# A change to a kernel

A Trainium2 kernel in raw Bass. Each change is traced through the code before it is run; then its result is given, and at the end why.

## The inputs

From the reference program:

~~~python
D_MODEL = 1024
BATCH = 1
SEQ = 1024
DEPTH = 1
CHUNK = 64
GDN_DK = 128
GDN_DV = 128
GDN_HEADS = D_MODEL // GDN_DV
GDN_QK_W = GDN_HEADS * GDN_DK
GDN_V_W = GDN_HEADS * GDN_DV
GDN_CONV = 4
GDN_CONV_W = 2 * GDN_QK_W + GDN_V_W
L2_EPS = 1e-6
RMS_EPS = 1e-6
SWA_HEAD_DIM = 64
SWA_Q_HEADS = D_MODEL // SWA_HEAD_DIM
SWA_KV_HEADS = 2
SWA_GROUP = SWA_Q_HEADS // SWA_KV_HEADS
SWA_Q_W = SWA_Q_HEADS * SWA_HEAD_DIM
SWA_KV_W = SWA_KV_HEADS * SWA_HEAD_DIM
WINDOW = 128
WIN_CHUNKS = WINDOW // CHUNK
N_BUCKETS = 32
MAX_DISTANCE = 128
PROJ_SIZES = (GDN_CONV_W, GDN_V_W, GDN_HEADS, GDN_HEADS, SWA_Q_W, SWA_KV_W, SWA_KV_W, D_MODEL, D_MODEL)
PROJ_WIDTH = sum(PROJ_SIZES)
N_GROUPS = 4
EXPERTS_PER_GROUP = 8
N_EXPERTS = N_GROUPS * EXPERTS_PER_GROUP
TOP_K = 2
EXPERT_FF = D_MODEL // 2
EXPERT_BLOCK = 256
LN_EPS = 1e-5
DEEPNORM_ALPHA = (2 * DEPTH) ** 0.25
DEEPNORM_BETA = (8 * DEPTH) ** -0.25
kernel_name = 'hybrid_gdn_swa_sink_hmoe_deepnorm_block'
~~~

The reference program's inputs, by name, type and shape:

~~~text
x: float32 [1, 1024, 1024]
c: float32 [1, 1024]
ln_in_g: float32 [1024]
ln_in_b: float32 [1024]
rel_bias: float32 [32, 16]
w_ada: float32 [1, 1024, 6144]
b_ada: float32 [1, 6144]
w_in: float32 [1, 1024, 7440]
conv_w: float32 [1, 4, 3072]
a_log: float32 [1, 8]
dt_bias: float32 [1, 8]
gdn_norm_w: float32 [1, 128]
sinks: float32 [1, 16]
w_out: float32 [1, 1024, 1024]
ln1_g: float32 [1, 1024]
ln1_b: float32 [1, 1024]
w_group: float32 [1, 1024, 4]
b_group: float32 [1, 4]
w_router: float32 [1, 1024, 32]
b_router: float32 [1, 32]
w_gate: float32 [1, 32, 1024, 512]
w_up: float32 [1, 32, 1024, 512]
w_down: float32 [1, 32, 512, 1024]
ln2_g: float32 [1, 1024]
ln2_b: float32 [1, 1024]
~~~

## The kernel

This version passes the check below. Parts that the changes do not touch are left out, as marked.

~~~python
from contextlib import ExitStack
import numpy as np
import concourse.bass as bass
from concourse import mybir
F32 = mybir.dt.float32
F16 = mybir.dt.float16
U32 = mybir.dt.uint32
I32 = mybir.dt.int32
ALU = mybir.AluOpType
ACT = mybir.ActivationFunctionType
X = mybir.AxisListType.X
P = 128
D = 1024
T = 1024
KC = D // P
TC = T // P
CHUNK = 64
H = 8
QH = 16
DH = 64
KEYS = 3 * CHUNK
# ... lines 22 to 25 left out
E = 32
FF = 512
NB = 2 * T // P + E
# ... lines 29 to 31 left out
ALPHA = 2.0 ** 0.25
W_SCALE = 64.0
# ... lines 34 to 83 left out
class Steps:
    def __init__(self, eng, sem):
        self.eng, self.sem, self.base, self.n = eng, sem, 0, 0
    def __call__(self, instruction):
        instruction.then_inc(self.sem, 1)
        self.n += 1
    def settle(self):
        self.eng.wait_ge(self.sem, self.base + self.n)
    def loop(self, start, end, per):
        base, n = self.base, self.n
        with self.eng.Fori(start, end) as i:
            self.base = base + n + (i - start) * per
            self.n = 0
            yield i
            assert self.n == per, (self.n, per)
        self.base, self.n = base, n + (end - start) * per
class Memory:
    def __init__(self, nc, ctx):
        self.nc, self.ctx, self.sems = nc, ctx, []
    def sem(self, name):
        self.sems.append(self.nc.alloc_semaphore(name=name))
        return self.sems[-1]
# ... lines 106 to 109 left out
    def sb(self, name, shape, dt=F32, ctx=None):
        return (ctx or self.ctx).enter_context(self.nc.sbuf_tensor(name, shape, dt))
    def const(self, name, rows=P):
# ... lines 113 to 117 left out
def prepare(nc, m, a):
    with ExitStack() as ctx:
# ... lines 120 to 126 left out
        stats = m.sb("ln_stats", [P, TC, 2, 6], ctx=ctx)
        mv = m.sb("ln_mean_var", [P, TC, 2], ctx=ctx)
        rstd = m.sb("ln_rstd", [P, TC], ctx=ctx)
        std = m.sb("ln_std", [P, TC], ctx=ctx)
        eps = m.sb("ln_eps", [P, 1], ctx=ctx)
# ... lines 132 to 135 left out
        u32_ok, hi_ok = m.sem("u_float32_ready"), m.sem("u_high_ready")
# ... lines 137 to 140 left out
        var_ok, std_ok, z_ok, ada_ok = m.sem("var_ready"), m.sem("std_ready"), m.sem("z_ready"), m.sem("ada_ready")
        zt, ut_ok = m.sem("z_transposed"), m.sem("ut_ready")
        dve_p, z_out, ada_out = m.sem("dve_steps_prepare"), m.sem("z_stored"), m.sem("ada_rows_stored")
        ps = m.ps
# ... lines 145 to 151 left out
        block = ctx.enter_context(nc.Block())
# ... lines 153 to 169 left out
        def _(pool):
            for c in range(TC):
                pool.wait_ge(z_ok, c + 1)
                pool.dma_start(z_view[:, c, :], x[:, c, :]).then_inc(z_out, 16)
            for n in range(2 * KC):
                k, cols = n // 2, slice((n % 2) * 512, (n % 2) * 512 + 512)
                pool.wait_ge(hi_ok, n + 1)
                nc.gpsimd.tensor_tensor(m.u[:, 1, k, cols], u32[:, n % 4, :], m.u[:, 0, k, cols], ALU.subtract).then_inc(ut_ok, 1)
            pool.wait_ge(z_out, 16 * TC)
        @block.tensor
        def _(pe):
# ... lines 181 to 198 left out
            def turn(n):
                k, half = n // 2, n % 2
# ... lines 201 to 214 left out
        def _(act):
# ... lines 216 to 223 left out
            def modulate(n):
                k, half = n // 2, n % 2
# ... lines 226 to 230 left out
                nc.scalar.activation(u32[:, n % 4, :], ps[:, 2 + n % 4, :], ACT.Identity,
                                     scale=m.mod[:, 0, k:k + 1], bias=m.mod[:, 1, k:k + 1]).then_inc(u32_ok, 1)
# ... lines 233 to 292 left out
def attention(nc, m, a):
    with ExitStack() as ctx:
# ... lines 295 to 297 left out
        w_in, hi_ok, lo_ok = [m.sem("w_attention_in0"), m.sem("w_attention_in1")], m.sem("w_attention_high"), m.sem("w_attention_low")
# ... lines 299 to 303 left out
        bias = m.sb("bias", [P, QH, KEYS], ctx=ctx)
# ... lines 305 to 317 left out
        zeroed, dve_p, turns = m.sem("attention_zeroed"), m.sem("dve_steps_attention"), m.sem("mask_turns")
        ps, sinks = m.ps, m.small[:, 16:32]
        w = a["w_in"][0].rearrange("(k p) n -> p k n", p=P)
        bias_dram = nc.dram_tensor("bias_scratch", (P, QH, 320), F32, kind="Internal").ap()
        block = ctx.enter_context(nc.Block())
        @block.sync
        def _(sp):
            sp.dma_start(rel[:], a["rel_bias"]).then_inc(rel_in, 16)
            for p in range(5):
                if p >= 2:
                    sp.wait_ge(lo_ok, p - 1)
                sp.dma_start(w_ring[:, p % 2, :, 0:2 * P], w[:, :, QB0 + p * 2 * P:QB0 + (p + 1) * 2 * P]).then_inc(w_in[p % 2], 16)
            sp.dma_start(w_ring[:, 0, :, 2 * P:], w[:, :, BA0:BA0 + 16]).then_inc(w_in[0], 16)
            sp.wait_ge(bias_rows, 1)
            sp.dma_start(bias_dram.rearrange("i h x -> h i x"), rel_rows[:].rearrange("h (o x) -> h o x", o=1).to_broadcast([QH, P, 320])
                         ).then_inc(bias_out, 16)
            sp.wait_ge(bias_out, 16)
            sp.dma_start(bias[:], bass.AP(tensor=bias_dram.tensor, offset=127, ap=[[QH * 320 - 1, P], [320, QH], [1, KEYS]])).then_inc(bias_in, 16)
        @block.tensor
        def _(pe):
            pe.wait_ge(rel_in, 16)
            pe.matmul(ps[0:QH, 7, 0:320], rel[:], m.const("one_hot", BUCKETS), start=True, stop=True).then_inc(bias_mm, 1)
            for n in range(18):
                j, half = n // 2, n % 2
# ... lines 342 to 394 left out
        def _(act):
# ... lines 396 to 403 left out
            for n in range(16):
                j, half = n // 2, n % 2
# ... lines 406 to 408 left out
                nc.scalar.activation(qt[:, j, half * 512:half * 512 + 512], ps[:, n % 4, :], ACT.Identity,
                                     scale=DH ** -0.5 / W_SCALE).then_inc(proj_used, 1)
# ... lines 411 to 435 left out
        def _(dve):
# ... lines 437 to 445 left out
            def split_low(p):
                dve.wait_ge(hi_ok, p + 1)
                if p >= 2:
                    dve.wait_ge(proj_mm, (p - 1) * 4)
                n = WIDE if p == 4 else 2 * P
                nc.vector.scalar_tensor_tensor(w16[:, p % 2, 1, :, 0:n], w_ring[:, p % 2, :, 0:n], W_SCALE, w16[:, p % 2, 0, :, 0:n],
                                               ALU.mult, ALU.subtract).then_inc(lo_ok, 1)
# ... lines 453 to 517 left out
def project(nc, m, a):
    PAIRS, NORMED = 12, 8
    with ExitStack() as ctx:
        w_ring = m.sb("w_qkv_ring", [P, 2, KC, 2 * P], ctx=ctx)
        w16 = m.sb("w_qkv_split", [P, 2, 2, KC, 2 * P], F16, ctx=ctx)
        hi_ok, lo_ok = m.sem("w_qkv_high_ready"), m.sem("w_qkv_low_ready")
        raw = m.sb("conv_in", [P, 2, 4 + T], ctx=ctx)
        acc = m.sb("conv_out", [P, 2, T], ctx=ctx)
        silu = m.sb("qkv_silu", [P, 2, 2, T], ctx=ctx)
# ... lines 527 to 530 left out
        eps = m.sb("norm_eps", [P, 1], ctx=ctx)
        w_in = [m.sem("w_qkv_in0"), m.sem("w_qkv_in1")]
        mm, copied, conv_ok, silu_ok, sq_ok = (m.sem(n) for n in ("qkv_summed", "qkv_copied", "conv_ready", "qkv_silu_ready", "squares_ready"))
        norm_mm, root_ok, unit_ok, zeroed, dve_p = (m.sem(n) for n in ("norms_summed", "norms_ready", "qk_unit_ready", "project_zeroed", "dve_steps_project"))
        stored = [m.sem("qkv_stored0"), m.sem("qkv_stored1")]
        yb_out = m.sem("attention_stored")
        ps = m.ps
        w = a["w_in"][0].rearrange("(k p) n -> p k n", p=P)
        conv = m.vecs[:, VEC_N:].rearrange("p (t n) -> p t n", t=4)
        block = ctx.enter_context(nc.Block())
        @block.sync
        def _(sp):
            def load(p, side):
                sp.dma_start(w_ring[:, side], w[:, :, bass.ds(p * 2 * P, 2 * P)]).then_inc(w_in[side], 16)
            load(0, 0)
            load(1, 1)
            sp.dma_start(m.yb_dram.rearrange("n p t -> p n t"), m.yb[:]).then_inc(yb_out, 16)
            with sp.Fori(1, PAIRS // 2) as i:
                for side in range(2):
                    sp.wait_ge(lo_ok, 2 * i - 1 + side)
                    load(2 * i + side, side)
            sp.wait_ge(yb_out, 16)
# ... lines 553 to 587 left out
        def _(act):
# ... lines 589 to 606 left out
            def roots(p):
# ... lines 608 to 610 left out
                nc.scalar.activation(inv[:].rearrange("p b (h t) -> p (b h) t", h=2), ps[:, 4:8, :], ACT.Sqrt,
                                     bias=eps[:, 0:1]).then_inc(root_ok, 1)
# ... lines 613 to 648 left out
        def _(dve):
# ... lines 650 to 652 left out
            def split_low(p, side):
                dve.wait_ge(hi_ok, p + 1)
                if not isinstance(p, int) or p >= 2:
                    dve.wait_ge(mm, p * 2 - 2)
                nc.vector.scalar_tensor_tensor(w16[:, side, 1], w_ring[:, side], W_SCALE, w16[:, side, 0], ALU.mult, ALU.subtract
                                               ).then_inc(lo_ok, 1)
# ... lines 659 to 689 left out
        def _(pool):
            def store(p, b, source):
                pool.dma_start(m.qkv_dram[bass.ds(p * 2 + b, 1)].rearrange("o p t -> p (o t)"), source).then_inc(stored[b], 16)
# ... lines 693 to 713 left out
def delta_rule(nc, m, a):
    with ExitStack() as ctx:
# ... lines 716 to 731 left out
        S = lambda name: sems[name]
        ps = m.ps
# ... lines 734 to 736 left out
        over = lambda name, k=0: m.const(name)[:, k * P:(k + 1) * P].rearrange("p (o t) -> p o t", o=1).to_broadcast([P, H, P])
        block = ctx.enter_context(nc.Block())
        @block.sync
        def _(sp):
            sp.dma_start(tiles[:], qkv[:, :, 0:P]).then_inc(S("qkv_in"), 16)
            with sp.Fori(1, TC) as c:
                sp.wait_ge(S("tok_mm"), c * 2)
                sp.wait_ge(S("qg_ok"), c)
                sp.dma_start(tiles[:], qkv[:, :, bass.ds(c * P, P)]).then_inc(S("qkv_in"), 16)
# ... lines 746 to 799 left out
                        last = pe.transpose(ps[:, 4 + 2 * i + h // 4, (h % 4) * P:(h % 4 + 1) * P], tiles[:, 16 - 8 * i + h, :], m.const("ident"))
# ... lines 801 to 974 left out
                nc.vector.tensor_tensor(t_[:], cm[:, 0], over("ident"), ALU.add).then_inc(S("t0_ok"), 1)
# ... lines 976 to 1068 left out
def merge(nc, m, a):
    with ExitStack() as ctx:
# ... lines 1071 to 1077 left out
        eps = m.sb("rms_eps", [P, 1], ctx=ctx)
# ... lines 1079 to 1081 left out
        sq_ok, rms_mm, rms_ok, unit_ok, mm, sig_ok, used, merged_ok, dve_p, eps_ok = (m.sem("merge_" + n) for n in (
            "squares", "rms_summed", "rms_ready", "unit_ready", "gates_summed", "sigmoids", "gates_used", "ready", "dve_steps", "eps"))
        turns, hi_ok, lo_ok = m.sem("merge_turns"), m.sem("w_gates_high_ready"), m.sem("w_gates_low_ready")
        ps = m.ps
# ... lines 1086 to 1093 left out
        block = ctx.enter_context(nc.Block())
        @block.sync
        def _(sp):
            def load(n, side):
                for j, first in enumerate((Z0, GA0, GB0)):
                    sp.dma_start(w_ring[:, side, j], w[:, :, bass.ds(n * P + first, P)]).then_inc(w_in[side], 16)
                sp.dma_start(yb[:, side, :], m.yb_dram[bass.ds(n, 1)].rearrange("o p t -> p (o t)")).then_inc(yb_in[side], 16)
# ... lines 1101 to 1184 left out
        def _(dve):
# ... lines 1186 to 1188 left out
            def split_low(i, side):
                dve.wait_ge(hi_ok, 2 * i + side + 1)
                if not isinstance(i, int):
                    dve.wait_ge(mm, i * 6 - 3 + 3 * side)
                nc.vector.scalar_tensor_tensor(w16[:, side, :, 1], w_ring[:, side], W_SCALE, w16[:, side, :, 0], ALU.mult, ALU.subtract
                                               ).then_inc(lo_ok, 1)
            def gated(n, side, i):
# ... lines 1196 to 1203 left out
                dve.wait_ge(used, n + 1)
# ... lines 1205 to 1217 left out
            def split_out_low(q):
                dve.wait_ge(hi_ok, H + q + 1)
                ks = slice(3 * q, min(3 * q + 3, KC))
                nc.vector.scalar_tensor_tensor(m.w_out[:, 1, ks, :], out_piece(q), W_SCALE, m.w_out[:, 0, ks, :], ALU.mult, ALU.subtract
                                               ).then_inc(lo_ok, 1)
# ... lines 1223 to 1233 left out
def mix(nc, m, a):
    with ExitStack() as ctx:
        z = m.sb("z_tile", [P, 2, D], ctx=ctx)
        rows = m.sb("alpha_ln_in_rows", [P, 2, D], ctx=ctx)
        ln1 = m.sb("ln1_rows", [P, 2, D], ctx=ctx)
        second = m.sb("u2_rows_scale_shift", [P, 2, D], ctx=ctx)
        mods = m.sb("gate1_shift2_scale2_rows", [P, 3, D], ctx=ctx)
        part = m.sb("mix_gated", [P, D], ctx=ctx)
        un = m.sb("u2_tile", [P, 2, D], ctx=ctx)
        us = m.sb("u2_tile_split", [P, 2, 2, D], F16, ctx=ctx)
        u2 = m.sb("u2_transposed", [P, 2, KC, P], ctx=ctx)
        stats = m.sb("ln1_stats", [P, 2, 6], ctx=ctx)
        mv = m.sb("ln1_mean_var", [P, 2], ctx=ctx)
        std = m.sb("ln1_std", [P, 1], ctx=ctx)
        rstd = m.sb("ln1_rstd", [P, 1], ctx=ctx)
        eps = m.sb("ln1_eps", [P, 1], ctx=ctx)
        wr = m.sb("w_router", [P, KC, 36], ctx=ctx)
        z_in = [m.sem("mix_z_in0"), m.sem("mix_z_in1")]
# ... lines 1252 to 1259 stand in the diff
        z_view = m.z_dram.rearrange("(c p) d -> p c d", p=P)
        u2_view = m.u2_dram.rearrange("(c p) s d -> p c s d", p=P)
        block = ctx.enter_context(nc.Block())
        @block.sync
        def _(sp):
            sp.dma_start(rows[:, 0, :], a["ln_in_g"].rearrange("(o d) -> o d", o=1).to_broadcast([P, D])).then_inc(rows_in, 16)
            sp.dma_start(rows[:, 1, :], a["ln_in_b"].rearrange("(o d) -> o d", o=1).to_broadcast([P, D])).then_inc(rows_in, 16)
            sp.dma_start(ln1[:, 0, :], a["ln1_g"].to_broadcast([P, D])).then_inc(ln1_in, 16)
            sp.dma_start(ln1[:, 1, :], a["ln1_b"].to_broadcast([P, D])).then_inc(ln1_in, 16)
            for r in range(3):
                sp.dma_start(mods[:, r, :], m.ada_dram[2 + r:3 + r, :].to_broadcast([P, D])).then_inc(ln1_in, 16)
            for c in range(2):
                sp.dma_start(z[:, c, :], z_view[:, c, :]).then_inc(z_in[c], 16)
            sp.dma_start(wr[:, :, 0:GROUPS], a["w_group"][0].rearrange("(k p) n -> p k n", p=P)).then_inc(wr_in, 16)
            sp.dma_start(wr[:, :, GROUPS:], a["w_router"][0].rearrange("(k p) n -> p k n", p=P)).then_inc(wr_in, 16)
            for c in range(TC):
                if c + 2 < TC:
                    sp.wait_ge(z_free, c + 1)
                    sp.dma_start(z[:, c % 2, :], z_view[:, c + 2, :]).then_inc(z_in[c % 2], 16)
                sp.wait_ge(hi_ok, c + 1)
                sp.wait_ge(lo_ok, c + 1)
# ... lines 1281 to 1284 left out
        def _(pe):
            def product(c):
                if c >= 2:
                    pe.wait_ge(used, c - 1)
# ... lines 1289 to 1294 left out
            def turn(c):
                pe.wait_ge(u_ok, c + 1)
# ... lines 1297 to 1316 left out
        def _(act):
            for c in range(TC):
                act.wait_ge(var_ok, c + 1)
                nc.scalar.activation(std[:], mv[:, 1:2], ACT.Sqrt, bias=eps[:, 0:1]).then_inc(std_ok, 1)
                act.wait_ge(u_ok, c + 1)
                if c >= 2:
                    act.wait_ge(stored[c % 2], 16 * (c // 2))
                nc.scalar.activation(us[:, c % 2, 0, :], un[:, c % 2, :], ACT.Identity).then_inc(hi_ok, 1)
                act.wait_ge(zt_mm, c + 1)
# ... lines 1326 to 1348 stand in the diff
            for r in range(2):
# ... lines 1350 to 1363 stand in the diff
                for s in range(2):
                    step(nc.vector.bn_stats(stats[:, s, :], part[:, s * 512:(s + 1) * 512]))
                step.settle()
                nc.vector.bn_aggr(mv[:], stats[:]).then_inc(var_ok, 1)
                dve.wait_ge(std_ok, c + 1)
                step(nc.vector.reciprocal(rstd[:], std[:]))
                step.settle()
                nc.vector.tensor_scalar(m.z1[:, c, :], part[:], mv[:, 0:1], rstd[:, 0:1], ALU.subtract, ALU.mult).then_inc(z1_ok, 1)
                dve.wait_ge(z1_ok, c + 1)
                if c >= 2:
                    dve.wait_ge(zt_mm, c - 1)
                    dve.wait_ge(hi_ok, c - 1)
                step(nc.vector.tensor_tensor(uc, m.z1[:, c, :], second[:, 0, :], ALU.mult))
                step.settle()
# ... lines 1378 to 1383 stand in the diff
def route(nc, m, a):
    with ExitStack() as ctx:
        g4 = m.sb("group_steps", [P, 3, TC, GROUPS], ctx=ctx)
# ... lines 1387 to 1402 left out
        bx = m.sb("block_experts", [P, 2, NB - E], ctx=ctx)
        empty = m.sb("slot_row_or_none", [P, NB], ctx=ctx)
        second = m.sb("slot_second_choice", [P, NB], ctx=ctx)
# ... lines 1406 to 1411 stand in the diff
        gl, el = m.logits[:, :, 0:GROUPS], m.logits[:, :, GROUPS:]
        iota = m.const("iota")
        b3 = lambda ap, n: ap.rearrange("p (c o) -> p c o", o=1).to_broadcast([P, ap.shape[1], n])
        over = lambda ap, n: ap.rearrange("p (o e) -> p o e", o=1).to_broadcast([P, n, ap.shape[1]])
        block = ctx.enter_context(nc.Block())
        @block.sync
        def _(sp):
# ... lines 1419 to 1424 stand in the diff
            pe.matmul(ps[:, 0, 0:TC * E], m.const("before"), e32[:, 5], start=True, stop=False)
            pe.matmul(ps[:, 0, 0:TC * E], m.const("ones"), pre[:, 0:TC, :], start=False, stop=True)
            pe.matmul(ps[:, 1, 0:E], m.const("ones"), pre[:, TC, :], start=True, stop=True).then_inc(rank_mm, 1)
            for n in range(2 * TC):
                pe.wait_ge(pairs, n + 1)
                pe.matmul(ps[:, 2, 0:2 * NB], lhs[:, n % 4, :], rhs[:, n % 4].rearrange("p j b -> p (j b)"),
                          start=(n == 0), stop=(n == 2 * TC - 1)).then_inc(table_mm, 1)
        @block.scalar
        def _(act):
            nc.scalar.activation(m.ident[:], m.const("ident"), ACT.Identity)
            nc.scalar.activation(m.ident16[:], m.const("ident"), ACT.Identity)
            act.wait_ge(gd, 1)
            nc.scalar.activation(g4[:, 2], g4[:, 2], ACT.Exp).then_inc(ex, 1)
            act.wait_ge(sel, 1)
            nc.scalar.activation(v[:, 5], v[:, 4], ACT.Exp).then_inc(ex, 1)
# ... lines 1440 to 1534 left out
def load_piece(m, a, sp, kind, e, q):
    k = 2 if kind == "down" else KC // 2
    sp.dma_start(staged(m, kind, q).rearrange("p (k n) -> p k n", k=k), weight_piece(a, kind, e, q)).then_inc(m.piece_in[kind + str(q)], 16)
def experts(nc, m, a):
    HALF = KC // 2
    with ExitStack() as ctx:
        w16 = m.sb("w_gate_up_split", [P, 2, 2, KC, FF], F16, ctx=ctx)
        wd16 = m.sb("w_down_split", [P, 2, FF // P, D], F16, ctx=ctx)
        idx = m.sb("slot_token_now", [P, 2], U32, ctx=ctx)
        row = m.sb("slot_row_now", [P, 2], U32, ctx=ctx)
        xg = m.sb("gathered", [P, 2, 2, D], F16, ctx=ctx)
        xt = m.sb("gathered_t", [P, 2, 2, KC, P], F16, ctx=ctx)
        sg = m.sb("gate_silu", [P, 2, FF], ctx=ctx)
        hid = m.sb("hidden", [P, 2, FF], ctx=ctx)
# ... lines 1549 to 1558 stand in the diff
        sp_turns, pool_turns = m.sem("moe_sp_turns"), m.sem("moe_pool_turns")
        ps = m.ps
        half16 = lambda b: ps[:, b, :].bitcast(F16)
        TURNS = NB // 2
        LEAST = E // 2
        GU = (2, 4)
        block = ctx.enter_context(nc.Block())
        def split(kind, part, q):
            if kind == "down":
                return wd16[:, part, 2 * q:2 * q + 2, :].rearrange("p k n -> p (k n)")
            return w16[:, KINDS.index(kind), part, q * HALF:(q + 1) * HALF, :].rearrange("p k n -> p (k n)")
        def turns(eng, work):
            for n in range(3):
# ... lines 1572 to 1581 stand in the diff
            t = (s - d) % 2
            return i - (d - s + t) // 2, t
        def exists(i, s, n=0):
            return not isinstance(i, int) or 2 * i + s >= n
        @block.sync
        def _(sp):
            def load(kind, i, s):
                if not exists(i, s):
                    return
                e = sp.value_load(m.blocks[0:1, 0, bass.ds(i * 2 + s, 1)], min_val=0, max_val=E - 1)
                for q in range(2):
                    if exists(i, s, 1):
                        sp.wait_ge(lo_ok[kind + str(q)], i * 2 + s)
                        sp.sem_inc(sp_turns, 1)
                    load_piece(m, a, sp, kind, e, q)
            def work(i):
                for s in range(2):
                    load("down", *back(i, s, 2))
# ... lines 1600 to 1607 stand in the diff
                load("down", j + 1, s)
        @block.gpsimd
        def _(pool):
            def gather(i, s):
                n = i * 2 + s
                if exists(i, s, 2):
                    pool.wait_ge(S("x_turned"), n - 1)
                nc.gpsimd.tensor_copy(idx[:, s:s + 1], m.slot_token[:, bass.ds(n, 1)]).then_inc(S("idx_ready"), 1)
                pool.wait_ge(S("idx_ready"), n + 1)
                pool.sem_inc(pool_turns, 1)
                pool.indirect_dma_start(xg[:, s].rearrange("p h d -> p (h d)"), None, m.u2_dram.rearrange("t h d -> t (h d)"),
                                        bass.IndirectOffsetOnAxis(ap=idx[:, s:s + 1], axis=0), bounds_check=T - 1, oob_is_err=False
                                        ).then_inc(x_in[s], 16)
            def store(i, s):
                if not exists(i, s):
                    return
                n = i * 2 + s
                if exists(i, s, 2):
                    pool.wait_ge(y_stored[s], i * 16)
                nc.gpsimd.tensor_copy(row[:, s:s + 1], m.slot_row[:, bass.ds(n, 1)]).then_inc(S("row_ready"), 1)
                pool.wait_ge(S("row_ready"), n + 1)
                pool.wait_ge(S("y_ready"), n + 1)
# ... lines 1630 to 1662 stand in the diff
            store(j + 1, 1)
            for s in range(2):
# ... lines 1665 to 1667 left out
        def _(pe):
            def turn_x(i, s):
                n = i * 2 + s
                pe.wait_ge(x_in[s], (i + 1) * 16)
                if exists(i, s, 1):
                    pe.wait_ge(S("x_hi"), n)
                    pe.wait_ge(S("x_lo"), n)
# ... lines 1675 to 1678 left out
                last.then_inc(S("x_turned"), 1)
            def product(j, i, s):
                n = i * 2 + s
                if j == 0:
                    pe.wait_ge(S("x_hi"), n + 1)
                    pe.wait_ge(S("x_lo"), n + 1)
                if exists(i, s, 2):
                    pe.wait_ge(S(("hidden_copied", "hidden_summed")[j]), n - 1)
                for q in range(2):
                    pe.wait_ge(lo_ok[KINDS[j] + str(q)], n + 1)
# ... lines 1689 to 1692 left out
                    last.then_inc(used[KINDS[j] + str(q)], 1)
            def turn_h(i, s):
                if not exists(i, s):
                    return
                pe.wait_ge(S("hidden_ready"), i * 2 + s + 1)
# ... lines 1698 to 1702 left out
                last.then_inc(S("hidden_turned"), 1)
            def down(i, s):
# ... lines 1705 to 1707 left out
                pe.wait_ge(S("hidden_copied"), n + 1)
                if exists(i, s, 1):
                    pe.wait_ge(S("y_ready"), n)
# ... lines 1711 to 1718 left out
            def work(i):
                for s in range(2):
                    turn_x(i, s)
                    down(*back(i, s, 2))
                    product(0, i, s)
                    turn_h(*back(i, s, 1))
                    product(1, i, s)
# ... lines 1726 to 1731 left out
        def _(act):
            def split_high(kind, i, s):
# ... lines 1734 to 1736 left out
                for q in "01":
                    act.wait_ge(m.piece_in[kind + q], (n + 1) * 16)
                    if exists(i, s, 1):
                        act.wait_ge(used[kind + q], n)
                    nc.scalar.activation(split(kind, 0, int(q)), staged(m, kind, int(q)), ACT.Identity, scale=W_SCALE).then_inc(hi_ok[kind + q], 1)
            def copy_x(i, s):
                if not exists(i, s):
                    return
                n = i * 2 + s
                act.wait_ge(S("x_turned"), n + 1)
                if exists(i, s, 2):
                    act.wait_ge(used["up1"], n - 1)
                nc.scalar.activation(xt[:, s, 0].rearrange("p k t -> p (k t)"), half16(0), ACT.Identity).then_inc(S("x_hi"), 1)
            def weigh(i, s):
# ... lines 1751 to 1753 left out
                act.wait_ge(used["down1"], n + 1)
                if exists(i, s, 2):
                    act.wait_ge(y_stored[s], i * 16)
                nc.scalar.activation(y[:, s, :].rearrange("p (h n) -> p h n", h=2), ps[:, 6:8, :], ACT.Identity, scale=m.slot_weight[:, bass.ds(n, 1)]
                                     ).then_inc(S("y_ready"), 1)
            def silu(i, s):
# ... lines 1760 to 1762 left out
                act.wait_ge(used["gate1"], n + 1)
                if exists(i, s, 2):
                    act.wait_ge(S("hidden_summed"), n - 1)
                nc.scalar.activation(sg[:, s, :], ps[:, GU[s], :], ACT.Silu, scale=1.0 / W_SCALE).then_inc(S("silu"), 1)
            def hidden_high(i, s):
# ... lines 1768 to 1770 left out
                act.wait_ge(S("hidden_summed"), n + 1)
                if exists(i, s, 2):
                    act.wait_ge(S("hidden_turned"), n - 1)
                nc.scalar.activation(h16[:, s, 0, :], hid[:, s, :], ACT.Identity).then_inc(S("hidden_hi"), 1)
            def copy_hidden(i, s):
                if not exists(i, s):
                    return
                n = i * 2 + s
                act.wait_ge(S("hidden_turned"), n + 1)
                if exists(i, s, 2):
                    act.wait_ge(used["down1"], n - 1)
# ... lines 1782 to 1798 stand in the diff
            copy_hidden(j + 1, 0)
            hidden_high(j + 1, 1)
            split_high("down", j + 1, 1)
            weigh(j + 1, 0)
            copy_hidden(j + 1, 1)
# ... lines 1804 to 1813 stand in the diff
            def copy_x(i, s):
                if not exists(i, s):
                    return
                n = i * 2 + s
                dve.wait_ge(S("x_turned"), n + 1)
                if exists(i, s, 2):
                    dve.wait_ge(used["up1"], n - 1)
                nc.vector.tensor_copy(xt[:, s, 1].rearrange("p k t -> p (k t)"), half16(1)).then_inc(S("x_lo"), 1)
            def hidden(i, s):
                if not exists(i, s):
                    return
                n = i * 2 + s
                dve.wait_ge(S("silu"), n + 1)
# ... lines 1827 to 1909 stand in the diff
            step(nc.vector.memset(eps[:], LN_EPS))
# ... lines 1911 to 1938 stand in the diff
                if c >= 1:
                    scalars(c - 1)
                if c >= 2:
                    scale(c - 2)
            scale(TC - 1)
def build(nc, a, out):
    with ExitStack() as ctx:
        m = Memory(nc, ctx)
        m.ps = ctx.enter_context(nc.psum_tensor("ps", [P, 8, 512], F32))
        m.ident = m.sb("identity", [P, P])
        m.ident16 = m.sb("identity_float16", [P, P], F16)
        m.u = m.sb("u_transposed", [P, 2, KC, T], F16)
        m.blocks = m.sb("block_table", [1, 3, NB], I32)
# ... lines 1952 to 1954 left out
        m.qkv_dram = nc.dram_tensor("qkv_scratch", (24, P, T), F32, kind="Internal").ap()
        m.yb_dram = nc.dram_tensor("attention_scratch", (KC, P, T), F32, kind="Internal").ap()
        m.ada_dram = nc.dram_tensor("ada_scratch", (6, D), F32, kind="Internal").ap()
# ... lines 1958 to 1963 stand in the diff
            m.vecs = m.sb("vector_columns", [P, VEC_N + 96], ctx=mid)
            m.small = m.sb("small_rows", [P, 72], ctx=mid)
# ... lines 1966 to 1968 left out
            with ExitStack() as early:
                prepare(nc, m, a)
                m.ba = m.sb("beta_and_decay_logits", [P, TC, 16], ctx=early)
                with ExitStack() as yb_ctx:
# ... lines 1973 to 1977 left out
                m.reuse_sems()
                m.w_out = m.sb("w_out_split", [P, 2, KC, D], F16, ctx=early)
# ... lines 1980 to 1985 stand in the diff
        m.reuse_sems()
        experts(nc, m, a)
        late.close()
        combine(nc, m, a, out)
ARGS = ["x", "w_ada", "w_in", "w_out", "w_gate", "w_up", "w_down", "rel_bias", "w_group", "w_router",
        "ln_in_g", "ln_in_b", "ln1_g", "ln1_b", "ln2_g", "ln2_b"]
# ... lines 1992 to 2009 left out
~~~

## The check

Each version is built for the chip and then run in the instruction-level simulator with its race detector on. The run must end, and the outputs must be finite and agree with the reference within bounds. A version can fail by a data race, a semaphore race, a deadlock, NaN or inf, wrong values, a read of memory that it has not written, or a refusal by the build. The simulator fills memory that was never written with NaN and refuses most reads of bytes that still belong to an earlier tile. The race detector takes semaphore waits and drains, with what follows from them, as order. Queue order serves between TensorE's matmuls and transposes, except in the row-tile case below; on another engine it does not order a compute instruction's write after an earlier compute instruction's read, whatever the distance. It also counts as data races, when nothing orders them, two engines on one PSUM bank and 32-partition quadrant, reads included; two matmuls from different row tiles of one tiling mode into one bank and quadrant; and two Pool instructions in which different Q7 cores both read or both write the same 16 partitions, the cores being counted from each operand's start partition. A wait on an engine's compute instruction covers its earlier compute instructions. Most reads of SBUF or PSUM bytes last written under another tensor's name are refused, padding included.

## Change 1, to the kernel above

~~~diff
--- before.py
+++ after.py
@@ -1252,8 +1252,8 @@
         rows_in, wr_in, mm, used, var_ok, std_ok, z1_ok, zt_mm, u2_ok, log_mm, dve_p, alpha_ok = (m.sem("mix_" + n) for n in (
             "rows_in", "w_router_in", "summed", "used", "var_ready", "std_ready", "z1_ready", "u2_turned", "u2_turned_copied", "logits_summed",
             "dve_steps", "logits_ready"))
-        ln1_in, rows_ok, za_ok, z_free, u_ok, hi_ok, lo_ok, pool_p = (m.sem("mix_" + n) for n in (
-            "ln1_rows_in", "rows_scaled", "z_scaled", "z_used", "u2_ready", "u2_high_ready", "u2_low_ready", "pool_steps"))
+        ln1_in, z_free, u_ok, hi_ok, lo_ok = (m.sem("mix_" + n) for n in (
+            "ln1_rows_in", "z_used", "u2_ready", "u2_high_ready", "u2_low_ready"))
         stored = [m.sem("mix_u2_stored0"), m.sem("mix_u2_stored1")]
         ps = m.ps
         merged = m.o[:].rearrange("p h t -> p (h t)").bitcast(F16).rearrange("p (h s t) -> p h s t", h=H, s=2)
@@ -1326,23 +1326,12 @@
                 if c >= 2:
                     act.wait_ge(log_mm, c - 1)
                 nc.scalar.activation(u2[:, c % 2].rearrange("p (h k) t -> p h (k t)", h=2), ps[:, 4:6, :], ACT.Identity).then_inc(u2_ok, 1)
-        @block.gpsimd
-        def _(pool):
-            step = Steps(pool, pool_p)
-            def scaled(c):
-                pool.wait_ge(z_in[c % 2], 16 * (c // 2 + 1))
-                step(nc.gpsimd.tensor_tensor(z[:, c % 2, :], z[:, c % 2, :], rows[:, 0, :], ALU.mult))
-                step.settle()
-                nc.gpsimd.tensor_tensor(z[:, c % 2, :], z[:, c % 2, :], rows[:, 1, :], ALU.add).then_inc(za_ok, 1)
-            pool.wait_ge(rows_ok, 1)
-            for c in range(TC):
-                scaled(c)
         @block.vector
         def _(dve):
             step = Steps(dve, dve_p)
             step(nc.vector.memset(eps[:], LN_EPS))
             dve.wait_ge(rows_in, 32)
-            nc.vector.tensor_scalar(rows[:], rows[:], ALPHA, None, ALU.mult).then_inc(rows_ok, 1)
+            step(nc.vector.tensor_scalar(rows[:], rows[:], ALPHA, None, ALU.mult))
             dve.wait_ge(ln1_in, 80)
             step(nc.vector.tensor_scalar(mods[:, 2, :], mods[:, 2, :], 1.0, None, ALU.add))
             step.settle()
@@ -1350,14 +1339,23 @@
                 step(nc.vector.tensor_tensor(second[:, r, :], ln1[:, r, :], mods[:, 2, :], ALU.mult))
             step.settle()
             step(nc.vector.tensor_tensor(second[:, 1, :], second[:, 1, :], mods[:, 1, :], ALU.add))
+            step(nc.vector.tensor_scalar(ln1[:], ln1[:], ALPHA, None, ALU.mult))
             step.settle()
+            def scaled(c):
+                zc = z[:, c % 2, :]
+                dve.wait_ge(z_in[c % 2], 16 * (c // 2 + 1))
+                step(nc.vector.tensor_tensor(zc, zc, rows[:, 0, :], ALU.mult))
+                step.settle()
+                step(nc.vector.tensor_tensor(zc, zc, rows[:, 1, :], ALU.add))
+                step.settle()
             for c in range(TC):
                 zc, uc = z[:, c % 2, :], un[:, c % 2, :]
+                if c == 0:
+                    scaled(c)
                 dve.wait_ge(mm, c + 1)
                 nc.vector.scalar_tensor_tensor(part[:].rearrange("p (h t) -> p h t", h=2), ps[:, 2 * (c % 2):2 * (c % 2) + 2, :], 1.0 / W_SCALE,
                                                mods[:, 0, :].rearrange("p (h t) -> p h t", h=2), ALU.mult, ALU.mult).then_inc(used, 1)
                 dve.wait_ge(used, c + 1)
-                dve.wait_ge(za_ok, c + 1)
                 step(nc.vector.tensor_tensor(part[:], zc, part[:], ALU.add))
                 step.settle()
                 dve.sem_inc(z_free, 1)
@@ -1378,6 +1376,11 @@
                 nc.vector.tensor_tensor(uc, uc, second[:, 1, :], ALU.add).then_inc(u_ok, 1)
                 dve.wait_ge(hi_ok, c + 1)
                 nc.vector.tensor_tensor(us[:, c % 2, 1, :], uc, us[:, c % 2, 0, :], ALU.subtract).then_inc(lo_ok, 1)
+                step(nc.vector.tensor_tensor(m.z1[:, c, :], m.z1[:, c, :], ln1[:, 0, :], ALU.mult))
+                step.settle()
+                step(nc.vector.tensor_tensor(m.z1[:, c, :], m.z1[:, c, :], ln1[:, 1, :], ALU.add))
+                if c + 1 < TC:
+                    scaled(c + 1)
             dve.wait_ge(log_mm, TC)
             nc.vector.tensor_tensor(m.logits[:], ps[:, 6, 0:TC * 36].rearrange("p (c n) -> p c n", c=TC),
                                     m.small[:, 32:68].rearrange("p (o n) -> p o n", o=1).to_broadcast([P, TC, 36]), ALU.add).then_inc(alpha_ok, 1)
@@ -1406,6 +1409,7 @@
         turns_used = m.sb("turns_in_use", [1, 1], ctx=ctx)
         lhs = m.sb("slot_one_hot", [P, 4, P], ctx=ctx)
         rhs = m.sb("block_one_hot", [P, 4, 2, NB], ctx=ctx)
+        tail_in = m.sem("tail_rows_in")
         gd, sel, ok, rank_mm, table_mm, pairs, dve_p, ex = (m.sem("route_" + n) for n in (
             "group_difference", "difference", "ok", "ranks_summed", "tables_summed", "pairs", "dve_steps", "exps"))
         ps = m.ps
@@ -1419,6 +1423,10 @@
             for kind in KINDS[0:2]:
                 for q in range(2):
                     load_piece(m, a, sp, kind, 0, q)
+            sp.dma_start(m.tail_rows[:, 0, :], a["ln2_g"].to_broadcast([P, D])).then_inc(tail_in, 16)
+            sp.dma_start(m.tail_rows[:, 1, :], a["ln2_b"].to_broadcast([P, D])).then_inc(tail_in, 16)
+            sp.dma_start(m.tail_rows[:, 2, :], m.ada_dram[5:6, :].to_broadcast([P, D])).then_inc(tail_in, 16)
+            sp.wait_ge(tail_in, 48)
         @block.tensor
         def _(pe):
             pe.wait_ge(ok, 1)
@@ -1549,10 +1557,8 @@
         h16 = m.sb("hidden_split", [P, 2, 2, FF], F16, ctx=ctx)
         ht = m.sb("hidden_t", [P, 2, 2, FF // P, P], F16, ctx=ctx)
         y = m.sb("block_output", [P, 2, D], ctx=ctx)
-        ln1 = m.sb("alpha_ln1_rows", [P, 2, D], ctx=ctx)
         hi_ok, lo_ok, used = ({n: m.sem(f"moe_{n}_{what}") for n in PIECES} for what in ("high", "low", "used"))
-        names = ("cleared idx_ready row_ready x_turned x_hi x_lo silu hidden_summed hidden_hi hidden_ready hidden_turned hidden_copied y_ready "
-                 "ln1_in residual").split()
+        names = ("cleared idx_ready row_ready x_turned x_hi x_lo silu hidden_summed hidden_hi hidden_ready hidden_turned hidden_copied y_ready").split()
         sems = {n: m.sem(f"moe_{n}") for n in names}
         S = lambda n: sems[n]
         y_stored, x_in = [m.sem("moe_y_stored0"), m.sem("moe_y_stored1")], [m.sem("moe_x_in0"), m.sem("moe_x_in1")]
@@ -1572,10 +1578,13 @@
                 work(n)
             with eng.Fori(3, LEAST) as i:
                 work(i)
-            with eng.Fori(LEAST, TURNS) as i:
-                go = eng.value_load(m.blocks[0:1, 1, bass.ds(i * 2, 1)], min_val=0, max_val=1)
+            def more(i):
+                go = eng.value_load(m.blocks[0:1, 1, i * 2:i * 2 + 1], min_val=0, max_val=1)
                 with eng.If(go > 0):
                     work(i)
+                    if i + 1 < TURNS:
+                        more(i + 1)
+            more(LEAST)
         def before_last(eng):
             return eng.value_load(m.blocks[0:1, 2, 1:2], min_val=LEAST - 2, max_val=TURNS - 2)
         def back(i, s, d):
@@ -1600,8 +1609,6 @@
                     if exists(i, s, 1):
                         load("gate", i, s)
                         load("up", i, s)
-            sp.dma_start(ln1[:, 0, :], a["ln1_g"].to_broadcast([P, D])).then_inc(S("ln1_in"), 16)
-            sp.dma_start(ln1[:, 1, :], a["ln1_b"].to_broadcast([P, D])).then_inc(S("ln1_in"), 16)
             turns(sp, work)
             j = before_last(sp)
             for s in range(2):
@@ -1630,33 +1637,12 @@
                 pool.sem_inc(pool_turns, 1)
                 pool.indirect_dma_start(m.y_dram, bass.IndirectOffsetOnAxis(ap=row[:, s:s + 1], axis=0), y[:, s, :], None,
                                         bounds_check=2 * T - 1, oob_is_err=False).then_inc(y_stored[s], 16)
-            def residual(i):
-                width = D // LEAST
-                cols = bass.ds(i * width, width)
-                if isinstance(i, int) and i == 0:
-                    pool.wait_ge(S("ln1_in"), 32)
-                    nc.gpsimd.tensor_scalar(ln1[:], ln1[:], ALPHA, None, ALU.mult).then_inc(S("residual"), 1)
-                    pool.wait_ge(S("residual"), 1)
-                over = lambda r: ln1[:, r, cols].rearrange("p (o w) -> p o w", o=1).to_broadcast([P, TC, width])
-                nc.gpsimd.tensor_tensor(m.z1[:, :, cols], m.z1[:, :, cols], over(0), ALU.mult).then_inc(S("residual"), 1)
-                pool.wait_ge(S("residual"), i * 2 + 2)
-                nc.gpsimd.tensor_tensor(m.z1[:, :, cols], m.z1[:, :, cols], over(1), ALU.add).then_inc(S("residual"), 1)
             def work(i):
                 for s in range(2):
                     gather(i, s)
                     store(*back(i, s, 3))
-            def static(i):
-                work(i)
-                residual(i)
             pool.wait_ge(S("cleared"), 1)
-            for n in range(3):
-                static(n)
-            with pool.Fori(3, LEAST) as i:
-                static(i)
-            with pool.Fori(LEAST, TURNS) as i:
-                go = pool.value_load(m.blocks[0:1, 1, bass.ds(i * 2, 1)], min_val=0, max_val=1)
-                with pool.If(go > 0):
-                    work(i)
+            turns(pool, work)
             j = before_last(pool)
             store(j, 1)
             store(j + 1, 0)
@@ -1782,17 +1768,16 @@
                 nc.scalar.activation(ht[:, s].rearrange("p h k t -> p (h k t)"), half16(GU[s]), ACT.Identity).then_inc(S("hidden_copied"), 1)
             def work(i):
                 for s in range(2):
-                    copy_x(*back(i, s, 1))
                     split_high("down", *back(i, s, 2))
                     weigh(*back(i, s, 3))
                     split_high("gate", i, s)
                     silu(*back(i, s, 1))
                     copy_hidden(*back(i, s, 2))
                     split_high("up", i, s)
+                    copy_x(i, s)
                     hidden_high(*back(i, s, 1))
             turns(act, work)
             j = before_last(act)
-            copy_x(j + 1, 1)
             split_high("down", j + 1, 0)
             weigh(j, 1)
             silu(j + 1, 1)
@@ -1804,10 +1789,10 @@
             weigh(j + 1, 1)
         @block.vector
         def _(dve):
-            def split_low(kind, i, s):
+            def split_low(kind, i, s, parts="01"):
                 if not exists(i, s):
                     return
-                for q in "01":
+                for q in parts:
                     dve.wait_ge(hi_ok[kind + q], i * 2 + s + 1)
                     nc.vector.scalar_tensor_tensor(split(kind, 1, int(q)), staged(m, kind, int(q)), W_SCALE, split(kind, 0, int(q)),
                                                    ALU.mult, ALU.subtract).then_inc(lo_ok[kind + q], 1)
@@ -1827,83 +1812,91 @@
                 dve.wait_ge(used["up1"], n + 1)
                 nc.vector.scalar_tensor_tensor(hid[:, s, :], ps[:, GU[s] + 1, :], 1.0 / W_SCALE, sg[:, s, :], ALU.mult, ALU.mult
                                                ).then_inc(S("hidden_summed"), 1)
-                dve.wait_ge(S("hidden_hi"), n + 1)
+            def hidden_low(i, s):
+                if not exists(i, s):
+                    return
+                dve.wait_ge(S("hidden_hi"), i * 2 + s + 1)
                 nc.vector.tensor_tensor(h16[:, s, 1, :], hid[:, s, :], h16[:, s, 0, :], ALU.subtract).then_inc(S("hidden_ready"), 1)
             def work(i):
                 for s in range(2):
-                    copy_x(*back(i, s, 1))
                     split_low("down", *back(i, s, 2))
                     split_low("gate", i, s)
-                    split_low("up", i, s)
+                    split_low("up", i, s, "0")
                     hidden(*back(i, s, 1))
+                    copy_x(i, s)
+                    split_low("up", i, s, "1")
+                    hidden_low(*back(i, s, 1))
             nc.vector.memset(xg[:], 0.0).then_inc(S("cleared"), 1)
             turns(dve, work)
             j = before_last(dve)
-            copy_x(j + 1, 1)
             split_low("down", j + 1, 0)
             hidden(j + 1, 1)
+            hidden_low(j + 1, 1)
             split_low("down", j + 1, 1)
 def combine(nc, m, a, out):
     RING = 4
     with ExitStack() as ctx:
         ys = m.sb("slot_rows", [P, RING, 2, D], ctx=ctx)
-        rows = m.sb("ln2_gate2_rows", [P, 3, D], ctx=ctx)
-        res = m.sb("output_tile", [P, 2, D], ctx=ctx)
-        stats = m.sb("ln2_stats", [P, 2, 6], ctx=ctx)
-        mv = m.sb("ln2_mean_var", [P, TC, 2], ctx=ctx)
+        rows = m.tail_rows
+        res = m.sb("output_tile", [P, 3, D], ctx=ctx)
+        square = m.sb("ln2_squares", [P, 2, D], ctx=ctx)
+        tot = m.sb("ln2_sums", [P, 2, TC], ctx=ctx)
+        mean = m.sb("ln2_minus_mean", [P, TC], ctx=ctx)
         std = m.sb("ln2_std", [P, TC], ctx=ctx)
         rstd = m.sb("ln2_rstd", [P, TC], ctx=ctx)
         shift = m.sb("ln2_minus_mean_rstd", [P, TC], ctx=ctx)
         eps = m.sb("ln2_eps", [P, 1], ctx=ctx)
-        rows_in, var_ok, std_ok, shift_ok, unit_ok, scaled_ok, used, dve_p = (m.sem("combine_" + n) for n in (
-            "rows_in", "var_ready", "std_ready", "shift_ready", "unit_ready", "scaled", "rows_used", "dve_steps"))
+        mean_ok, std_ok, shift_ok, unit_ok, scaled_ok, added, used, dve_p, act_p = (m.sem("combine_" + n) for n in (
+            "mean_ready", "std_ready", "shift_ready", "unit_ready", "scaled", "choices_added", "rows_used", "dve_steps", "act_steps"))
         y_in = [m.sem(f"combine_y_in{s}") for s in range(RING)]
         res_ok = m.sem("combine_result_ready")
-        out_done = [m.sem("combine_stored0"), m.sem("combine_stored1")]
+        out_done = [m.sem(f"combine_stored{s}") for s in range(3)]
+        ps = m.ps
         out_view = out[0].rearrange("(c p) d -> p c d", p=P)
         y_view = m.y_dram.rearrange("(k c p) d -> p c k d", k=2, p=P)
         block = ctx.enter_context(nc.Block())
         @block.sync
         def _(sp):
-            def load(c):
+            for c in range(TC):
+                if c >= RING:
+                    sp.wait_ge(added, c - RING + 1)
                 sp.dma_start(ys[:, c % RING], y_view[:, c]).then_inc(y_in[c % RING], 16)
-            load(0)
-            sp.dma_start(rows[:, 2, :], m.ada_dram[5:6, :].to_broadcast([P, D])).then_inc(rows_in, 16)
-            for c in range(1, RING):
-                load(c)
-            sp.dma_start(rows[:, 0, :], a["ln2_g"].to_broadcast([P, D])).then_inc(rows_in, 16)
-            sp.dma_start(rows[:, 1, :], a["ln2_b"].to_broadcast([P, D])).then_inc(rows_in, 16)
-            for c in range(RING, TC):
-                sp.wait_ge(used, c - RING + 1)
-                load(c)
+        @block.tensor
+        def _(pe):
+            for c in range(TC):
+                pe.wait_ge(y_in[c % RING], 16 * (c // RING + 1))
+                if c >= 4:
+                    pe.wait_ge(used, c - 3)
+                for half in range(2):
+                    for k in range(2):
+                        last = pe.matmul(ps[:, 2 * (c % 4) + half, :], m.ident[:], ys[:, c % RING, k, half * 512:half * 512 + 512],
+                                         start=(k == 0), stop=(k == 1))
+                last.then_inc(added, 1)
         @block.gpsimd
         def _(pool):
             for c in range(TC):
-                pool.wait_ge(scaled_ok, c + 1)
-                nc.gpsimd.tensor_tensor(res[:, c % 2, :], res[:, c % 2, :], rows[:, 1, :], ALU.add).then_inc(res_ok, 1)
+                pool.wait_ge(res_ok, c + 1)
+                pool.dma_start(out_view[:, c, :], res[:, c % 3, :]).then_inc(out_done[c % 3], 16)
+            for s in range(3):
+                pool.wait_ge(out_done[s], 16 * len(range(s, TC, 3)))
         @block.scalar
         def _(act):
+            def moments(c):
+                act.wait_ge(mean_ok, c + 1)
+                nc.scalar.activation(square[:, c % 2, :], m.z1[:, c, :], ACT.Square, bias=mean[:, c:c + 1], accum_out=tot[:, 1, c:c + 1]).then_inc(act_p, 1)
+                act.wait_ge(act_p, c + 1)
+                nc.scalar.activation(std[:, c:c + 1], tot[:, 1, c:c + 1], ACT.Sqrt, scale=1.0 / D, bias=eps[:, 0:1]).then_inc(std_ok, 1)
             def unit(c):
                 act.wait_ge(shift_ok, c + 1)
-                if c >= 2:
-                    act.wait_ge(out_done[c % 2], 16 * (c // 2))
-                nc.scalar.activation(res[:, c % 2, :], m.z1[:, c, :], ACT.Identity, scale=rstd[:, c:c + 1], bias=shift[:, c:c + 1]
+                if c >= 3:
+                    act.wait_ge(out_done[c % 3], 16 * (c // 3))
+                nc.scalar.activation(res[:, c % 3, :], m.z1[:, c, :], ACT.Identity, scale=rstd[:, c:c + 1], bias=shift[:, c:c + 1]
                                      ).then_inc(unit_ok, 1)
-            def store(c):
-                act.wait_ge(res_ok, c + 1)
-                act.dma_start(out_view[:, c, :], res[:, c % 2, :]).then_inc(out_done[c % 2], 16)
             for c in range(TC):
-                act.wait_ge(var_ok, c + 1)
-                nc.scalar.activation(std[:, c:c + 1], mv[:, c, 1:2], ACT.Sqrt, bias=eps[:, 0:1]).then_inc(std_ok, 1)
-                if c >= 2:
-                    store(c - 2)
+                moments(c)
                 if c >= 1:
                     unit(c - 1)
-            store(TC - 2)
             unit(TC - 1)
-            store(TC - 1)
-            for s in range(2):
-                act.wait_ge(out_done[s], 16 * TC // 2)
         @block.vector
         def _(dve):
             step = Steps(dve, dve_p)
@@ -1911,28 +1904,23 @@
             step.settle()
             def sums(c):
                 zc, yc = m.z1[:, c, :], ys[:, c % RING, 0, :]
-                dve.wait_ge(y_in[c % RING], 16 * (c // RING + 1))
-                step(nc.vector.tensor_tensor(yc, yc, ys[:, c % RING, 1, :], ALU.add))
-                step.settle()
-                if c == 0:
-                    dve.wait_ge(rows_in, 48)
-                step(nc.vector.tensor_tensor(yc, yc, rows[:, 2, :], ALU.mult))
-                step.settle()
-                nc.vector.tensor_tensor(zc, zc, yc, ALU.add).then_inc(used, 1)
+                dve.wait_ge(added, c + 1)
+                nc.vector.tensor_tensor(yc.rearrange("p (h n) -> p h n", h=2), ps[:, 2 * (c % 4):2 * (c % 4) + 2, :],
+                                        rows[:, 2, :].rearrange("p (h n) -> p h n", h=2), ALU.mult).then_inc(used, 1)
                 dve.wait_ge(used, c + 1)
-                for s in range(2):
-                    step(nc.vector.bn_stats(stats[:, s, :], zc[:, s * 512:(s + 1) * 512]))
-                step.settle()
-                nc.vector.bn_aggr(mv[:, c, :], stats[:]).then_inc(var_ok, 1)
-                dve.wait_ge(var_ok, c + 1)
+                step(nc.vector.scalar_tensor_tensor(zc, yc, 1.0, zc, ALU.mult, ALU.add, accum_out=tot[:, 0, c:c + 1]))
+                step.settle()
+                nc.vector.tensor_scalar(mean[:, c:c + 1], tot[:, 0, c:c + 1], -1.0 / D, None, ALU.mult).then_inc(mean_ok, 1)
             def scalars(c):
                 dve.wait_ge(std_ok, c + 1)
                 step(nc.vector.reciprocal(rstd[:, c:c + 1], std[:, c:c + 1]))
                 step.settle()
-                nc.vector.scalar_tensor_tensor(shift[:, c:c + 1], mv[:, c, 0:1], -1.0, rstd[:, c:c + 1], ALU.mult, ALU.mult).then_inc(shift_ok, 1)
+                nc.vector.tensor_tensor(shift[:, c:c + 1], mean[:, c:c + 1], rstd[:, c:c + 1], ALU.mult).then_inc(shift_ok, 1)
             def scale(c):
                 dve.wait_ge(unit_ok, c + 1)
-                nc.vector.tensor_tensor(res[:, c % 2, :], res[:, c % 2, :], rows[:, 0, :], ALU.mult).then_inc(scaled_ok, 1)
+                step(nc.vector.tensor_tensor(res[:, c % 3, :], res[:, c % 3, :], rows[:, 0, :], ALU.mult))
+                step.settle()
+                nc.vector.tensor_tensor(res[:, c % 3, :], res[:, c % 3, :], rows[:, 1, :], ALU.add).then_inc(res_ok, 1)
             for c in range(TC + 1):
                 if c < TC:
                     sums(c)
@@ -1958,6 +1946,7 @@
         m.z_dram = nc.dram_tensor("z_scratch", (T, D), F32, kind="Internal").ap()
         m.u2_dram = nc.dram_tensor("u2_scratch", (T, 2, D), F16, kind="Internal").ap()
         m.y_dram = nc.dram_tensor("slots_scratch", (2 * T, D), F32, kind="Internal").ap()
+        tail = ctx.enter_context(ExitStack())
         late = ctx.enter_context(ExitStack())
         with ExitStack() as mid:
             m.table = m.sb("table", [P, CONST_W], ctx=mid)
@@ -1980,6 +1969,7 @@
                 merge(nc, m, a)
                 m.z1 = m.u[:].rearrange("p s k t -> p (s k t)").bitcast(F32).rearrange("p (k t) -> p k t", k=KC)
                 mix(nc, m, a)
+            m.tail_rows = tail.enter_context(nc.sbuf_tensor("ln2_gate2_rows", [P, 3, D], F32, side="right"))
             m.stage = late.enter_context(nc.sbuf_tensor("w_staged", [P, 6, 2048], F32, side="right"))
             m.piece_in = {n: nc.alloc_semaphore(name=f"moe_{n}_in") for n in PIECES}
             route(nc, m, a)
~~~

### Trace

1. The diff in order.
 - Mix semaphores: `rows_ok`, `za_ok`, `pool_p` go.
 - Mix Pool block goes; DVE takes `scaled(c)` on `z[:, c % 2]`.
 - DVE scales `rows` and `ln1` by ALPHA, then applies `ln1` to `m.z1[:, c]` at the end of each trip.
 - Route: `tail_in`, three DMAs into `m.tail_rows`.
 - Experts: `ln1`, `ln1_in`, `residual` go; dynamic turns become nested `If`s; Pool uses `turns`; `copy_x` moves to its own step on ACT and DVE; `hidden` splits into `hidden` and `hidden_low`; `split_low` takes parts.
 - Combine: PE adds the two choices into `ps`, moments come from accumulators, `res` has 3 slots, Pool stores, SP waits on `added`.
 - Build: `tail` stack and `m.tail_rows` on the right side.

2. Mix, `z` ring. Does each `scaled` see its data? c=0: `z_in[0]` ≥ 16, multiply, settle, add, settle. c=1 runs at the end of trip 0 with `z_in[1]` ≥ 16. c=2: `z_in[0]` ≥ 32; SP issued that load after `z_free` ≥ 1, which DVE sent in trip 0 after the settle behind the `part` add. Last, c=7: `z_in[1]` ≥ 64, load issued after `z_free` ≥ 6. No circular wait, since trip c waits only for a load freed in trip c-2.

3. Mix, `ln1` and `m.z1`. The ALPHA scale of `ln1` overwrites what the `second` multiplications read; the `step.settle()` after the `for r in range(2)` loop lies between. The settle after the scale precedes all trips. `m.z1[:, c]` is written under `z1_ok`, waited for; its read into `uc` is settled; then it is multiplied, settled and added. The last add has no wait behind it, but it shares its position with the `m.logits` write: the block's end stands behind both. The arithmetic equals the removed `residual`: z1·(α·g) + α·b.

4. Tail rows. 3·1024·4 = 12 KiB replaces the 8 KiB of `ln1` in experts, a 4 KiB growth. Known expert tensors are 88 KiB, stage 48, tail 12, `m.u` 32, identities 0.75: about 181 KiB, with small tables beside them, against about 208. `tail` is entered before `late`, and `late.close()` comes first, so the right side releases in stack order. All three rows are written under this name in route, and `sp.wait_ge(tail_in, 48)` needs all three DMAs. Closed.

5. Nested turns. LEAST=16, TURNS=24. `more(16)` loads `blocks[0:1, 1, 32:33]`, and the deepest loads 46:47, inside NB=48. The skipped tail matches only if flags never rise after falling; the epilogue's single `before_last` index already assumes a contiguous run of turns. Register use by nesting is not settled by the printed lines.

6. Experts, does moving `copy_x` lock PE, ACT and DVE? At step n PE does `turn_x(n)`, `down(n-2)`, `product(0, n)`, `turn_h(n-1)`, `product(1, n)`. ACT reaches `copy_x(n)` after "up" high(n), whose `used` ≥ n comes from `product(1, n-1)`, PE's step n-1. Then `x_turned` ≥ n+1 needs `x_hi`, `x_lo` ≥ n, from step n-1. DVE's "up" part "0" waits for high(n), `hidden(n-1)` waits for `silu` ≥ n and `used["up1"]` ≥ n, then copies x. ACT's `hidden_high(n-1)` follows `hidden_summed` ≥ n, and `hidden_low(n-1)` follows that. At n=0, `back` gives (-1, 1), which `exists` rejects. The epilogue drops `copy_x(N)`, already done in the last step. No cycle.

7. Is `hid[:, s]` overwritten under `hidden_low(n-2)`? `hidden(n)` waits for `used["up1"]` ≥ n+1, that is `product(1, n)`. PE issues it after `turn_h(n-1)`, which waited for `hidden_ready` ≥ n, covering `hidden_low(n-1)` and earlier. `h16[:, s, 1]` is protected through `hidden_hi`, since ACT waited for `hidden_turned` ≥ n-1. `xt` slot s waits for `used["up1"]` ≥ n-1 on both engines. Closed.

8. Combine, PSUM. PE at c writes banks 2(c%4) and 2(c%4)+1, one group per bank. c=0 uses 0,1; c=3 uses 6,7; c=4 reuses 0,1 after `used` ≥ 1, DVE's read of c=0. c=7 waits for `used` ≥ 4. DVE reads only after `added` ≥ c+1. The operands `m.ident` and `ys` are both F32 in SBUF, and 512 columns fill one bank, as the Trainium skill's PSUM page permits. Closed.

9. Combine, `ys` ring. Old SP waited for `used`, DVE's final read of `yc`. New SP: `if c >= RING: sp.wait_ge(added, c - RING + 1)`, and `added` is incremented by PE's last matmul. Is PE the last user of the slot? `zc, yc = m.z1[:, c, :], ys[:, c % RING, 0, :]`: DVE waits `added` ≥ c+1, then writes `yc` from `ps`, waits for `used`, and reads `yc` in the `scalar_tensor_tensor`. So the slot stays in use after `added`.

10. Numbers. c=0: PE finishes, `added` = 1. DVE is released to write `ys[:, 0, 0, :]`, then to read it. SP at c=4 is released by the same `added` ≥ 1 and starts a DMA over all of `ys[:, 0]`. SP has no wait on `used` or anything of DVE's. DVE does not wait for `y_in` at c=0. PE's `used` ≥ 1 wait at c=4 holds the matmul, not the DMA. DMA write against DVE write and read of one slot is unordered. c=5, 6, 7 repeat it on slots 1, 2, 3 with `added` ≥ 2, 3, 4. The suspicion stands.

11. Remaining combine, briefly. `res` slot c%3 is rewritten after `out_done[c % 3]` ≥ 16·(c//3); c=3 needs 16, c=6 needs 32. Pool's closing counts are 48, 48, 32 for slots 0, 1, 2. `tot`, `mean`, `std` use per-c columns, with `act_p` between the accumulator write and its read. `mean` holds the negative mean, so Square takes z-mean and `shift` = -mean·rstd. Values are right if the slot is undisturbed.

12. Weighing. No circular wait appeared, and space stays clear. The one uncertainty at build is registers in the nesting, unsupported by any line. The `ys` reload against DVE's `yc` follows from the missing wait itself on every schedule, because a race detector needs no actual overlap. The forecast is a data race in combine.

Verdict before the run: it fails with a data race (chance of passing: 4 in 100).

### Result

The version failed with a data race.

~~~text
RaceCondition: Single-core race (core 0)
WRITE(slot_rows) without proper synchronization with prior op WRITE(slot_rows) that updates combine_y_in0 to 32, but this WRITE only waited on combine_y_in0 >= 16 since its last clear or decrement (114 increments before that are not counted). The prior op is SDMA packets on HWDGE queue of SP (qSPDynamicHW) engines 0,1,2,3,4,5,6,7,8,9,10,11,12,13,14,15 (#331 on engine 0).
Prior Instruction I-13985 :  SP DMACopy wait:S[combine_choices_added]>=1 out=[dt.float32@slot_rows_set:[[8192, 128], [1024, 2], [1, 1024]]] in=[dt.float32@slots_scratch_set+524288:[[1024, 128], [1048576, 2], [1, 1024]]] queue=qSPDynamicHW mode=Copy oob_is_err=True cce_op=AluOpType.bypass single_packet=False ant_dge_precooked=True  update:S[combine_y_in0]+=16
Current Instruction I-14119 : DVE TensorTensor wait:S[combine_choices_added]>=1 out=[dt.float32@slot_rows_set:[[8192, 128], [1, 1024]]] in=[dt.float32@ps_set:[[4096, 128], [1, 1024]], dt.float32@ln2_gate2_rows_set+2048:[[3072, 128], [1, 1024]]] op=AluOpType.mult  update:S[combine_rows_used]++1
~~~

## Trying a fix

Steps 9 and 10 found it. The prior operation is SP's c=4 reload of `slot_rows` (`combine_y_in0` to 32); the current one is DVE's c=0 `yc` write. Both wait only for `combine_choices_added` ≥ 1. `used` precedes the last `yc` read; `mean_ok` follows it.

~~~diff
--- before.py
+++ after.py
@@ -1860,5 +1860,5 @@
             for c in range(TC):
                 if c >= RING:
-                    sp.wait_ge(added, c - RING + 1)
+                    sp.wait_ge(mean_ok, c - RING + 1)
                 sp.dma_start(ys[:, c % RING], y_view[:, c]).then_inc(y_in[c % RING], 16)
         @block.tensor
~~~

`mean_ok` rises after `step.settle()` covers the read of `yc`, and DVE's earlier wait on `added` brings PE's reads along. At c=4 SP needs count 1, at c=7 count 4, which trips 0 to 3 supply without a later reload, so no cycle appears. No space or semaphore is added. The remaining risk is later combine trips and the output values, which the stopped run had not reached. Chance of passing: 90 in 100.

The patched version passed the check.

The run confirms the repaired order and the later trips' values; the patched version was not run on a chip. The patch cures the fault. It gives up the early reload at PE's last read, but keeps PE's sum and the rest of the change. SP also waits for the small `mean` instruction, which does not touch the slot; a `dve.sem_inc` right after the preceding `step.settle()`, as for `z_free`, would leave that instruction out of the wait (not run).

## Why change 1 failed

The rule comes from the check: a DMA's write into a slot must be ordered, by waits or drains and what follows from them, behind every earlier write of its bytes and behind every earlier read by a compute engine. The old kernel had it: SP waited for `used`, which was raised by DVE's last instruction to read `yc`.

A chip could be harmed (not run): the Trainium skill's architecture page says engines run in parallel, ordered only by semaphores. The load could replace `yc` before DVE reads it, or DVE's late write could spoil chunk 4 before PE reads it.

The trace in hindsight. Steps 9 and 10 decided it, and both hold. Recounted: 88 KiB of expert tensors, 46:47 as deepest load, `out_done` 48, 48, 32. The last sentence of step 2 is off by one: `scaled(c + 1)` runs in DVE's trip c and waits for a load freed in trip c-1, so there is still no circular wait. Step 5 left register use by the nested `If`s open; the patched version keeps that nesting and passed, so the build accepts it. Step 3 took the block's end as order behind the last `m.z1` add, which no printed line shows; the patched version has the same add and passed.

To carry over. When the semaphore that frees a ring slot changes, list every remaining access to that slot, including an in-place result written into it, and check that the waits before the refill cover, directly or through other waits, the last access of each engine.
